# A change to a kernel

A Trainium2 kernel in Tile. Each change is traced through the code before it is run; then its result is given, and at the end why.

## The inputs

From the reference program:

~~~python
D_MODEL = 1024
BATCH = 1
SEQ = 256
DEPTH = 1
HEAD_DIM = 64
MIX_W = D_MODEL // 2
N_BRANCH = 3
POOL_WINDOWS = (2, 4, 8, 16)
POOL_GROUPS = len(POOL_WINDOWS)
POOL_GC = MIX_W // POOL_GROUPS
NSA_HEADS = MIX_W // HEAD_DIM
NSA_KV_GROUPS = 2
NSA_HPG = NSA_HEADS // NSA_KV_GROUPS
CMP_LEN = 32
CMP_STRIDE = 16
CMP_HID = 4 * HEAD_DIM
SEL_LEN = 64
N_SEL = 16
WINDOW = 512
FOX_HEADS = MIX_W // HEAD_DIM
Q_BLOCK = 128
N_EXPERTS = 32
TOP_K = 4
D_FF = D_MODEL
SWIGLU_LIMIT = 7.0
SWIGLU_ALPHA = 1.702
MOE_BLOCK = 256
LN_EPS = 1e-5
NEG_INF = -1e30
SCALE = HEAD_DIM ** -0.5
ALPHA = (2 * DEPTH) ** 0.25
BETA = (8 * DEPTH) ** -0.25
FORGET_BIAS_LO = 1.0
FORGET_BIAS_HI = 6.0
SPLIT_SIZES = (
    MIX_W,
    NSA_HEADS * HEAD_DIM,
    N_BRANCH * 2 * NSA_KV_GROUPS * HEAD_DIM,
    N_BRANCH * NSA_HEADS,
    3 * FOX_HEADS * HEAD_DIM,
    FOX_HEADS,
    N_BRANCH * D_MODEL,
)
SPLIT_IDX = tuple(sum(SPLIT_SIZES[:i + 1]) for i in range(len(SPLIT_SIZES) - 1))
def setup_inputs(seed: int = 0) -> dict:
    key = jax.random.key(seed)
    ks = jax.random.split(key, 24)
    L, D = DEPTH, D_MODEL
    def nrm(k, shape, scale):
        return jax.random.normal(k, shape, jnp.float32) * scale
    b_in = nrm(ks[2], (L, IN_WIDTH), 0.02)
    b_in = b_in.at[:, FOX_F_OFFSET:FOX_F_OFFSET + FOX_HEADS].add(
        jnp.linspace(FORGET_BIAS_LO, FORGET_BIAS_HI, FOX_HEADS))
    return {
        'x': nrm(ks[0], (BATCH, SEQ, D), 1.0),
        'w_in': nrm(ks[1], (L, D, IN_WIDTH), D ** -0.5),
        'b_in': b_in,
        'pool_w': nrm(ks[3], (L, POOL_GROUPS, POOL_GC, POOL_GC), POOL_GC ** -0.5),
        'pool_b': nrm(ks[4], (L, POOL_GROUPS, POOL_GC), 0.02),
        'pool_scale': 1.0 + nrm(ks[5], (L, MIX_W), 0.02),
        'cmp_pos': nrm(ks[6], (L, 2, CMP_LEN, HEAD_DIM), 0.02),
        'cmp_w1': nrm(ks[7], (L, 2, CMP_LEN * HEAD_DIM, CMP_HID), (CMP_LEN * HEAD_DIM) ** -0.5),
        'cmp_b1': nrm(ks[8], (L, 2, CMP_HID), 0.02),
        'cmp_w2': nrm(ks[9], (L, 2, CMP_HID, HEAD_DIM), CMP_HID ** -0.5),
        'cmp_b2': nrm(ks[10], (L, 2, HEAD_DIM), 0.02),
        'w_up': nrm(ks[11], (L, N_BRANCH, MIX_W, D), MIX_W ** -0.5),
        'w_o': nrm(ks[12], (L, D, D), BETA * D ** -0.5),
        'ln1_g': 1.0 + nrm(ks[13], (L, D), 0.02),
        'ln1_b': nrm(ks[14], (L, D), 0.02),
        'router_w': nrm(ks[15], (L, D, N_EXPERTS), D ** -0.5),
        'router_b': nrm(ks[16], (L, N_EXPERTS), 0.01),
        'moe_w1': nrm(ks[17], (L, N_EXPERTS, D, 2 * D_FF), D ** -0.5),
        'moe_b1': nrm(ks[18], (L, N_EXPERTS, 2 * D_FF), 0.02),
        'moe_w2': nrm(ks[19], (L, N_EXPERTS, D_FF, D), BETA * D_FF ** -0.5),
        'moe_b2': nrm(ks[20], (L, N_EXPERTS, D), 0.02),
        'ln2_g': 1.0 + nrm(ks[21], (L, D), 0.02),
        'ln2_b': nrm(ks[22], (L, D), 0.02),
    }
def setup_inputs(seed=0):
    import zlib
    import numpy as np
    out = dict(_drawn_inputs(seed))
    spreads = {}
    factors = {'pool_b': 3.627,
     'pool_scale': 4.145,
     'cmp_pos': 21.538,
     'cmp_b1': 8.0,
     'cmp_b2': 8.0,
     'router_b': 3.544,
     'moe_b1': 8.0,
     'moe_b2': 6.374,
     'ln2_g': 7.588,
     'ln2_b': 7.797}
    for name, (base, spread) in spreads.items():
        noise = np.random.default_rng([zlib.crc32(name.encode()), seed]).standard_normal(out[name].shape)
        drawn = base * np.exp(spread * noise) if base else spread * noise
        out[name] = __import__('jax').numpy.asarray(drawn.astype(out[name].dtype))
    for name, factor in factors.items():
        out[name] = (out[name] * factor).astype(out[name].dtype)
    return out
~~~

## The kernel

This version passes the check below. Parts that the changes do not touch are left out, as marked.

~~~python
from contextlib import ExitStack
import numpy as np
import concourse.bass as bass
import concourse.tile as tile
from concourse import mybir
from concourse.bass import ds
from concourse._compat import with_exitstack
F32 = mybir.dt.float32
F32R = mybir.dt.float32r
BF = mybir.dt.bfloat16
I32 = mybir.dt.int32
U32 = mybir.dt.uint32
AF = mybir.ActivationFunctionType
OP = mybir.AluOpType
AX = mybir.AxisListType
PSUM = bass.MemoryType.PSUM
D = 1024
T = 256
E = 32
FF = 1024
K = 4
SLOTS = 64
ALPHA = 2.0 ** 0.25
EPS = 1e-5
NEG = -1e30
NA = 8
NB = 8
NC = 5
WARM_X = 24, 3, 3, 3, 14
WARM_R = 3, 10, 8
SUMS = 8
MID = 13
LIMIT = 7.0
C_GM = 3360
class Pinned:
    def __init__(self, tc, engine):
        self.tc, self.engine = tc, engine
    def __getattr__(self, name):
        f = getattr(self.engine, name)
        return lambda *a, **k: self.tc.keep_in_program_order(f(*a, **k))
@with_exitstack
def hybrid(ctx: ExitStack, tc: tile.TileContext, A, out, dbg=None):
    nc = tc.nc
    PE, DVE, ACT = Pinned(tc, nc.tensor), Pinned(tc, nc.vector), Pinned(tc, nc.scalar)
    GPS = Pinned(tc, nc.gpsimd)
    A = {n: a[0] for n, a in A.items()}
    def dump(name, src):
        if dbg and name in dbg:
            nc.gpsimd.dma_start(dbg[name], src)
    ring_a = ctx.enter_context(tc.tile_pool(name="ring_a", bufs=NA, side="left"))
    consts = ctx.enter_context(tc.tile_pool(name="consts", bufs=1, side="left"))
# ... lines 52 to 54 left out
    def new_w():
        r = order[turn[0] % len(order)]
        turn[0] += 1
        return rings[r].tile([128, 2048], F32, name="w")
    def load_w(src, k, c):
        v = new_w()[:, :k * c].rearrange("p (k c) -> p k c", k=k)
        i = nc.sync.dma_start(v, src)
        if 'c' in rings:
            tc.keep_in_program_order(i)
        return v
    def split(hi, lo, src, copy=nc.vector.tensor_copy, sub=nc.vector):
        copy(hi, src)
        return sub.tensor_tensor(lo, src, hi.bitcast(F32), op=OP.subtract).ins
    def mm3(p, a, b, first, last, pe=nc.tensor, **kw):
        ah, al = a
        bh, bl = b
        pe.matmul(p, ah, bh, start=first, stop=False, **kw)
        pe.matmul(p, ah, bl, start=False, stop=False, **kw)
        pe.matmul(p, al, bh, start=False, stop=last, **kw)
    ident = consts.tile([128, 128], F32, name="ident")
    ident_b = consts.tile([128, 128], BF, name="ident_b")
    iota_e = consts.tile([128, E], F32, name="iota_e")
    nc.gpsimd.iota(iota_e, pattern=[[1, E]], base=0, channel_multiplier=0,
                   allow_small_or_imprecise_dtypes=True)
    iota_s = consts.tile([128, SLOTS], F32, name="iota_s")
    nc.gpsimd.iota(iota_s, pattern=[[1, SLOTS]], base=1, channel_multiplier=0,
                   allow_small_or_imprecise_dtypes=True)
    before = consts.tile([128, 128], BF, name="before")
    ones_b = consts.tile([128, 128], BF, name="ones_b")
    nc.vector.memset(ones_b, 1.0)
    eps_c = consts.tile([128, 1], F32, name="eps_c")
    nc.vector.memset(eps_c, EPS)
    rws = consts.tile([128, 2, 8, E], F32, name="rws")
    rw, rwg = rws[:, 0], rws[:, 1]
    rb = consts.tile([1, E], F32, name="rb")
    cnts = consts.tile([1, E + 1], I32, name="cnts")
    rbg = cnts[:, :E].bitcast(F32)
    b1T = consts.tile([128, 16, E], F32, name="b1T")
    x1 = consts.tile([128, 2, D], F32, name="x1")
    def statistics(st):
        mv = lp.tile([128, 2], F32, name="bn_mv", bufs=2)
        DVE.bn_aggr(mv, st)
        rs = lp.tile([128, 1], F32, name="rstd", bufs=2)
        ACT.activation(rs, mv[:, 1:2], AF.Sqrt, bias=eps_c, scale=1.0)
        return mv[:, 0:1], rs
    mx = ExitStack()
    lp = ctx.enter_context(tc.tile_pool(name="late", bufs=1, side="right"))
    xp = ctx.enter_context(tc.tile_pool(name="ring_x", bufs=2, side="right", reuse_waits="tile"))
    lw = ExitStack()
    wp = lw.enter_context(tc.tile_pool(name="latew", bufs=1, side="right", reuse_waits="tile"))
    ps = mx.enter_context(tc.tile_pool(name="mixps", bufs=2, space=PSUM))
    ex = ExitStack()
    mp = ex.enter_context(tc.tile_pool(name="early", bufs=1, side="left"))
    mf = ex.enter_context(tc.tile_pool(name="earlyf", bufs=1, side="left"))
    wk = ex.enter_context(tc.tile_pool(name="earlywk", bufs=2, side="left"))
    jp = wk.tile([128, 128], F32, name="jp", tag="pu")
    nc.gpsimd.iota(jp, pattern=[[1, 128]], base=0, channel_multiplier=-1,
                   allow_small_or_imprecise_dtypes=True)
    nc.vector.tensor_scalar(ident, jp, 0.0, None, op0=OP.is_equal)
    nc.vector.tensor_scalar(ident_b, jp, 0.0, None, op0=OP.is_equal)
    nc.vector.tensor_scalar(before, jp, 0.0, None, op0=OP.is_gt)
    def mm_tile(cols=256):
        return ps.tile([128, 512], F32, name="mm", bufs=3)[:, :cols]
# ... lines 118 to 123 left out
    def win(*cols):
        w = new_w().rearrange("p (k c) -> p k c", k=8)
        o = 0
        for c0, c1 in cols:
            nc.sync.dma_start(w[:, :, o:o + c1 - c0], wr[:, :, c0:c1])
            o += c1 - c0
        return w
    rows = mp.tile([128, 128], F32, name="rows")
    nc.vector.memset(rows, 0.0)
    nrow = [0]
    def put_rows(src, n):
        r = nrow[0]
        nc.sync.dma_start(rows[r:r + n, :src.shape[-1]], src)
        nrow[0] += n
        return r
    def seg(a, b):
        return A['b_in'][a:b].rearrange("(r c) -> r c", c=128)
    def win_tile():
        return new_w().rearrange("p (k c) -> p k c", k=8)
    def win_part(w, o, c0):
        nc.sync.dma_start(w[:, :, o:o + 128], wr[:, :, c0:c0 + 128])
    w_cmp, w_kd, w_vd = win_tile(), win_tile(), win_tile()
    wgf = mp.tile([128, 8, 32], F32, name="wgf", tag="s1")
    R_A = put_rows(seg(0, 1792), 14)
    win_part(w_cmp, 0, 1024)
    R_POS = put_rows(A['cmp_pos'].rearrange("v (j l) d -> (v j) (l d)", l=2), 32)
    win_part(w_cmp, 128, 1152)
    nrow[0] = 64
    R_F = put_rows(seg(1816, 2840), 8)
    win_part(w_kd, 0, 1280)
    R_G = put_rows(seg(C_GM, C_GM + 3072), 24)
    win_part(w_kd, 128, 1536)
    R_GF = put_rows(A['b_in'][3352:3360].unsqueeze(0), 1)
# ... lines 157 to 160 left out
    R_PB = put_rows(A['pool_b'], 4)
    R_PS = put_rows(A['pool_scale'].rearrange("(r c) -> r c", c=128), 4)
# ... lines 163 to 165 left out
    R_L = put_rows(A['ln1_g'].rearrange("(r c) -> r c", c=128), 8)
    put_rows(A['ln1_b'].rearrange("(r c) -> r c", c=128), 8)
    bv = mf.tile([128, 768], F32, name="bv")
# ... lines 169 to 172 left out
    jp2 = wk.tile([128, T], F32, name="jp2", tag="u")
    nc.gpsimd.iota(jp2, pattern=[[1, T]], base=0, channel_multiplier=-1,
                   allow_small_or_imprecise_dtypes=True)
    negb = mf.tile([128, 128], BF, name="negb")
    nc.vector.tensor_scalar(negb, jp, 0.0, NEG, op0=OP.is_gt, op1=OP.mult)
    tri = mp.tile([128, T], F32, name="tri")
    nc.vector.tensor_scalar(tri, jp2, 0.0, -1.0, op0=OP.is_ge, op1=OP.mult)
    cval = wk.tile([128, 256], F32, name="cval", tag="u")
    nc.gpsimd.iota(cval, pattern=[[-128, 2], [0, 8], [16, 16]], base=31, channel_multiplier=-1,
                   allow_small_or_imprecise_dtypes=True)
    cneg = mp.tile([128, 256], BF, name="cneg")
    nc.vector.tensor_scalar(cneg, cval, 0.0, NEG, op0=OP.is_gt, op1=OP.mult)
    cok = mp.tile([128, 256], F32, name="cok")
    nc.vector.tensor_scalar(cok, cval, 0.0, None, op0=OP.is_le)
    bval = mp.tile([128, 8], F32, name="bval")
    nc.gpsimd.iota(bval, pattern=[[-16, 8]], base=0, channel_multiplier=1,
                   allow_small_or_imprecise_dtypes=True)
    blk = mp.tile([128, 8], F32, name="blk")
    nc.vector.tensor_scalar(blk, bval, 0.0, None, op0=OP.is_ge)
    blk2 = mp.tile([128, 8], F32, name="blk2")
    nc.vector.tensor_scalar(blk2, bval, 16.0, None, op0=OP.is_lt)
    nc.vector.tensor_tensor(blk, blk, blk2, op=OP.mult)
    cnt = mp.tile([128, 16], F32, name="cnt")
    nc.gpsimd.iota(cnt, pattern=[[1, 16]], base=1, channel_multiplier=0,
                   allow_small_or_imprecise_dtypes=True)
    rcnt = mp.tile([128, 16], F32, name="rcnt")
    nc.vector.reciprocal(rcnt, cnt)
    warm_p = ps.tile([128, 512], F32, name="sc", bufs=2)[:, :128]
    def warm0(n):
        for i in range(n):
            PE.matmul(warm_p, ones_b, ones_b, start=(i == 0), stop=(i == n - 1))
    def split_pair(w, k):
        return [w[:, v].rearrange("p (k c) -> p k c", k=k) for v in range(2)]
    def hi_lo(k):
        return split_pair(wp.tile([128, 2, 1024], F32R, name="ws", bufs=3), k)
    xh = xp.tile([128, 8, T], F32R, name="xh", tag="w")
    xl = xp.tile([128, 8, T], F32R, name="xl", tag="w")
# ... lines 210 to 222 left out
    bc = lp.tile([128, 128], F32, name="bc")
    bch = lp.tile([128, 24], F32, name="bch")
    def turn_rows(h, pe, dve):
        r = slice(h * 64, (h + 1) * 64)
        p = mm_tile(64)
        pe.transpose(p, rows[r], ident[r, r])
        dve.tensor_copy(bc[:, r], p)
    def col(r):
        return bc[:, r:r + 1]
    def fm(w, c0, parts=None, pe=None, p=None):
        hi, lo = parts or hi_lo(8)
        if not parts:
# ... lines 235 to 244 left out
        return p
    def tokmajor(w, c0, n, dst, bias, pe=nc.tensor):
        q = 1024 // n
        parts = []
# ... lines 249 to 258 left out
    hps = ps.tile([128, 256], F32, name="hps", tag="pv", bufs=1)
    kwin = []
    DVE.tensor_tensor(w0[1], w_cmp[:, :, 0:128], w0[0].bitcast(F32), op=OP.subtract)
    w1 = hi_lo(8)
    split(*w1, w_cmp[:, :, 128:256], ACT.copy, DVE)
    cmp_p = [fm(None, 0, w0, PE, ps.tile([128, 512], F32, name="ptp", bufs=2)[:, :256])]
    kd_parts = [None, None]
    def kd_split(br):
        kd_parts[br] = hi_lo(8)
        split(*kd_parts[br], w_kd[:, :, br * 128:(br + 1) * 128], ACT.copy, DVE)
    kd_split(0)
    turn_rows(0, PE, DVE)
    cmp_p.append(fm(None, 0, w1, PE, ps.tile([128, 512], F32, name="ptp", bufs=2)[:, :256]))
    kd_split(1)
    for i in range(2):
        p = cmp_p[i]
        kw = mp.tile([128, 16, 2, 16], F32, name=f"kwin{i}", tag="kv2", bufs=2)
        nc.gpsimd.memset(kw, 0.0)
        for g in range(2):
            k2 = wk.tile([128, T], F32, name="k2", tag="u")
# ... lines 279 to 290 left out
    nc3 = mf.tile([72, T], BF, name="nc3")
    nc.gpsimd.memset(nc3, 0.0)
    kd = []
    for br in range(2):
        p = fm(None, 0, kd_parts[br])
        kt = mp.tile([128, 2, T], F32, name=f"kd{br}")
# ... lines 297 to 304 left out
    gt = mp.tile([128, 2, 24], F32, name="gt")
    lf = mp.tile([128, 2, 8], F32, name="lf")
    wgh = mp.tile([128, 8, 32], F32R, name="wgh")
    wgl = mp.tile([128, 8, 32], F32R, name="wgl")
# ... lines 309 to 312 left out
    zT = mp.tile([32, T], F32, name="zT")
    nc.scalar.activation(zT, p, AF.Identity, bias=bc[:32, R_GF:R_GF + 1], scale=1.0)
    vd = mp.tile([128, 2, 2, 128], F32, name="vd")
# ... lines 316 to 320 left out
    z = mp.tile([128, 2, 32], F32, name="z")
# ... lines 322 to 325 left out
    a = mp.tile([128, 2, 8], F32, name="fabs")
# ... lines 327 to 330 left out
    for _ in tok:
        pass
    def cmp_load(j2):
        return [load_w(A['cmp_w1'][i].rearrange("(j p) h -> p j h", p=128)[:, j2 * 8:(j2 + 1) * 8, :], 8, 256)
                for i in range(2)]
    def cmp_mm(ws, j2):
        for j in range(8):
            for i in range(2):
                jj = j2 * 8 + j
                o = jj % 2 * 64 + i * 32
                nc.tensor.matmul(hps[o:o + 32, :], kwin[i][:, jj], ws[i][:, j, :], start=(jj < 2), stop=(jj > 13))
    qn = mp.tile([128, 4, T], F32, name="qn")
# ... lines 343 to 350 left out
    nr = wk.tile([40, T], F32, name="nr", tag="u")
# ... lines 352 to 355 left out
    ys = {}
    def y_tiles(n):
        ys[n] = split_pair(wp.tile([128, 2, 1024], F32R, name="ys", bufs=2), 4)
        return ys[n]
    nc.sync.dma_start(bv[:, 256:768], A['b_in'][2840:3352].partition_broadcast(128))
    cb1 = mp.tile([64, 256], F32, name="cb1")
    for i in range(2):
        nc.sync.dma_start(cb1[i * 32:(i + 1) * 32, :], A['cmp_b1'][i].partition_broadcast(32))
    cw2 = mp.tile([128, 2, 2, 64], F32, name="cw2")
    for i in range(2):
        nc.sync.dma_start(cw2[:, i], A['cmp_w2'][i].rearrange("(k p) d -> p k d", p=128))
    cb2 = mp.tile([128, 64], F32, name="cb2")
# ... lines 368 to 371 left out
    pw = mp.tile([128, 4, 128], F32, name="pw")
    nc.sync.dma_start(pw, A['pool_w'].rearrange("g c d -> c g d"))
    y_tiles(0)
    gate = [wp.tile([128, T], F32, name=f"gate{j}") for j in range(8)]
    mg = [wp.tile([128, T], F32, name=f"mg{j}") for j in range(8)]
    qf = mf.tile([128, 4, T], F32, name="qf")
    kf = mf.tile([128, 4, T], F32, name="kf")
    vf = mf.tile([128, 2, 512], F32, name="vf")
# ... lines 380 to 394 left out
    def pool_units():
        yh, yl = ys[0]
        sums = []
        for gi in range(4):
# ... lines 399 to 401 left out
            u = wk.tile([128, T], F32, name="pu", bufs=2)
            nc.scalar.activation(u, p, AF.Identity, bias=col(R_A + gi), scale=1.0)
            s = u
            for lv in range(gi + 1):
                sh = 1 << lv
                s2 = wk.tile([128, T], F32, name="us", bufs=4)
# ... lines 408 to 420 left out
    def pool_out(gi, s, yh, yl):
        p = mm_tile(256)
        nc.tensor.matmul(p, pw[:, gi, :], s, start=True, stop=True)
        yf = wk.tile([128, T], F32, name="yf", tag="u")
        nc.vector.tensor_scalar(yf, p, col(R_PB + gi), col(R_PS + gi), op0=OP.add, op1=OP.mult)
        split(yh[:, gi], yl[:, gi], yf)
    def gate_units(n):
        for c in range(4):
            w = win((C_GM + n * 1024 + c * 256, C_GM + n * 1024 + (c + 1) * 256))
            for i in range(2):
                p = fm(w, i * 128)
                j = c * 2 + i
                nc.scalar.activation(gate[j], p, AF.Tanh, bias=bch[:, n * 8 + j:n * 8 + j + 1], scale=0.5)
                if pending:
                    pending.pop()()
                yield
    def load_up(n, h):
        return load_w(A['w_up'][n].rearrange("(k p) d -> p k d", p=128)[:, :, h * 512:(h + 1) * 512], 4, 512)
# ... lines 439 to 460 left out
    def stream_b():
        yield from fox_units()
        yield from pool_units()
        yield from gate_units(0)
        yield from up_units(0)
        done.append(0)
        yield from gate_units(1)
    def cmp_steps():
        hb = wk.tile([64, 256], F32, name="hb", tag="u")
        hu = wk.tile([64, 256], F32, name="hu", tag="pu")
# ... lines 471 to 473 left out
        h3 = wk.tile([64, 256], F32, name="h3", tag="u")
# ... lines 475 to 480 left out
        w2k = mp.tile([128, 2, 2, 64], F32, name="w2k", tag="s1")
# ... lines 482 to 487 left out
        hT = mp.tile([128, 2, 64], F32, name="hT")
# ... lines 489 to 491 left out
        hv = mp.tile([128, 2, 2, 4, 16], F32, name="hv")
# ... lines 493 to 501 left out
        kcb = mp.tile([128, 2, 2, 16], F32, name="kcb")
        nc.vector.memset(kcb, 0.0)
        for hp in range(2):
# ... lines 505 to 507 left out
        vcs = mp.tile([128, 64], F32, name="vcs")
# ... lines 509 to 514 left out
        sp = ps.tile([128, 512], F32, name="sc", bufs=2)[:, :256]
# ... lines 516 to 521 left out
        cm = mp.tile([128, 16], F32, name="cm")
        nc.vector.tensor_reduce(cm, sp3, axis=AX.X, op=OP.max)
        cp = mp.tile([128, 16, 16], F32, name="cp")
        nc.vector.tensor_tensor(cp, sp3, cm.unsqueeze(2).to_broadcast([128, 16, 16]), op=OP.subtract)
        nc.scalar.activation(cp, cp, AF.Exp, scale=0.125)
        cs = mp.tile([128, 16], F32, name="cs")
        nc.vector.tensor_reduce(cs, cp, axis=AX.X, op=OP.add)
# ... lines 529 to 532 left out
        nc.gpsimd.tensor_tensor(cp, cp, cs.unsqueeze(2).to_broadcast([128, 16, 16]), op=OP.mult)
# ... lines 534 to 539 left out
    vcb = mp.tile([128, 8, 64], F32, name="vcb", tag="kv2", bufs=2)
    ptc = mp.tile([128, T], F32, name="ptc")
    gt4 = gt.rearrange("p t (h b) -> p t h b", b=3)
    COLS = (slice(0, 128), slice(128, 384))
    def score(q, kk, gates, fox):
        S = [ps.tile([128, 512], F32, name="sc", bufs=2) for _ in range(2)]
        P = [wk.tile([128, 384], F32, name="P", bufs=4) for _ in range(2)]
# ... lines 547 to 551 left out
        for hp in range(2):
# ... lines 553 to 559 left out
        nm = wk.tile([128, 2, 2], F32, name="nmx", bufs=4)
        sm = wk.tile([128, 2, 2], F32, name="smx", bufs=4)
        for hp in range(2):
# ... lines 563 to 565 left out
        for hp in range(2):
# ... lines 567 to 572 left out
        for hp in range(2):
# ... lines 574 to 579 left out
    def turn_p(P):
        PT = []
        for hp in range(2):
            tp = ps.tile([128, 512], F32, name="ptp", bufs=2)[:, :384]
            for b in range(3):
                nc.tensor.transpose(tp[:, b * 128:(b + 1) * 128], P[hp][:, b * 128:(b + 1) * 128], ident)
            pt = wk.tile([128, 384], F32, name="PT", bufs=2)
            nc.scalar.copy(pt, tp)
            PT.append(pt)
        return PT
    def pv(yps, PT, vv, first):
        for t in range(2):
            for hp in range(2):
                nc.tensor.matmul(yps[hp * 64:(hp + 1) * 64, t * 128:], vv(t, hp), PT[hp][:, 256 * t:256 + 128 * t],
                                 start=(first and t == 0), stop=False, skip_group_check=True)
    def stream_a():
# ... lines 596 to 604 left out
        def sc(job):
            n, i, br = job
            if n == 1:
                return score(qn[:, i], kd[br][:, i // 2], gt4[:, :, 2 * i:2 * i + 2, br + 1], None)
            return score(qf[:, i], kf[:, i], None, 2 * i)
        P = sc(jobs[0])
        yield
        yield
        for m, (n, i, br) in enumerate(jobs):
            Pn = sc(jobs[m + 1]) if m + 1 < len(jobs) else None
            yield
            PT = turn_p(P)
            yield
            if br == 0:
                yps = ps.tile([128, T], F32, name="yps", tag="pv", bufs=1)
# ... lines 620 to 633 left out
            P = Pn
    sel8 = mf.tile([72, 8], BF, name="sel8")
# ... lines 636 to 639 left out
    def units(n):
        for _ in range(n):
            next(b)
# ... lines 643 to 647 left out
    for _ in stream_a():
        next(b, None)
    ex.close()
    for v in 'bd':
        rings[v] = ctx.enter_context(tc.tile_pool(name=f"ring_{v}", bufs=NB // 2, side="left", reuse_waits="tile"))
    turn[0] = 0
    order[:] = ['b'] * 4 + ['a'] * 4 + ['d'] * 4 + ['a'] * (NA - 4)
    for _ in b:
        pass
    for _ in up_units(1):
        pass
    for _ in gate_units(2):
# ... lines 660 to 668 left out
    for dt in up_units(2, wu):
        mgh.append(wp.tile([128, T], F32R, name="mgh", tag=f"gate{dt}"))
        mgl.append(wp.tile([128, T], F32R, name="mgl", tag=f"mg{dt - 1}") if dt else
                   lp.tile([128, 1024], F32R, name="mgl", tag="ext")[:, :T])
        nc.scalar.mul(mgh[dt], mg[dt], 0.5)
        nc.vector.scalar_tensor_tensor(mgl[dt], mg[dt], 0.5, mgh[dt].bitcast(F32), op0=OP.mult, op1=OP.subtract)
    wos = {}
    def wo_split(k, copy, sub):
        wos[k] = [v.rearrange("p k c -> p (k c)") for v in (y_tiles(3) if k in (0, 1, 4, 5) else hi_lo(1))]
        split(*wos[k], wo[k // 2][:, k % 2], copy, sub)
    def wo_mm(p, t, k, h, first, last, pe=nc.tensor, part=slice(0, 512)):
        s = slice(t * 128, (t + 1) * 128)
        hs = slice(h * 512 + part.start, h * 512 + part.stop)
        mm3(p[h][:, part], (mgh[k][:, s], mgl[k][:, s]), [v[:, hs] for v in wos[k]], first, last, pe, skip_group_check=True)
    stats1 = [lp.tile([128, 4, 6], F32, name=f"stats{t}") for t in range(2)]
    def residual(p, t, h, part=slice(0, 512)):
        c = x1[:, t, h * 512 + part.start:h * 512 + part.stop]
        DVE.scalar_tensor_tensor(c, c, ALPHA, p[h][:, part], op0=OP.mult, op1=OP.add)
    def bn1(t, h, q):
        c = h * 2 + q
        DVE.bn_stats(stats1[t][:, c, :], x1[:, t, c * 256:(c + 1) * 256])
    def center(t, h, s):
        v = x1[:, t, h * 512:(h + 1) * 512]
        DVE.tensor_scalar(v, v, s[0], s[1], op0=OP.subtract, op1=OP.mult)
    def gain(t, h, v, eng=DVE):
        c = slice(h * 512, (h + 1) * 512)
        x = x1[:, t, c]
        eng.tensor_tensor(x, x, gb[:, v, c], op=(OP.mult, OP.add)[v])
    def norm1(t, h, s):
        c = slice(h * 512, (h + 1) * 512)
        v = x1[:, t, c]
        DVE.scalar_tensor_tensor(v, v, s[0], gb[:, 0, c], op0=OP.subtract, op1=OP.mult)
        DVE.scalar_tensor_tensor(v, v, s[1], gb[:, 1, c], op0=OP.mult, op1=OP.add)
    p0 = [mm_tile(512) for _ in range(2)]
    p1 = [ps.tile([128, 512], F32, name="sc", bufs=2) for _ in range(2)]
    for k in range(8):
        wo_split(k, nc.scalar.copy, nc.gpsimd if k in (0, 2) else nc.vector)
# ... lines 706 to 710 left out
    ext = lp.tile([128, 1024], F32, name="ext")
    G = lp.tile([128, 2, E], F32, name="G")
    M = lp.tile([128, 2, E], BF, name="M")
    rk = lp.tile([128, 2, E], F32, name="rk")
    tops, hots = [], []
    def turn_x1(t, p, kq):
        for j in range(4):
            k = kq * 4 + j
            PE.transpose(p[:, j * 128:(j + 1) * 128], x1[:, t, k * 128:(k + 1) * 128], ident)
    def logits(p, xT, kq, w, b):
        for k in range(kq * 4, kq * 4 + 4):
            PE.matmul(p, xT[:, k], w[:, k, :], start=(k == 0), stop=False)
        if kq:
            PE.matmul(p, ident[0:1, 0:1].to_broadcast([1, 128]), b, start=False, stop=True)
    def choose(p, t):
        top = lp.tile([128, 8], F32, name="top", bufs=2)
        DVE.max(top, p)
        ix = lp.tile([128, 8], U32, name="ix", bufs=2)
        DVE.max_index(ix, top, p)
        tops.append(top)
        return ix
    def chosen(ix, t):
        oh = lp.tile([128, K, E], F32, name="oh", bufs=2)
        DVE.tensor_tensor(oh, iota_e[:, None, :].to_broadcast([128, K, E]),
                          ix[:, :K].unsqueeze(2).to_broadcast([128, K, E]), op=OP.is_equal)
        with nc.allow_low_precision("zeros and ones"):
            DVE.tensor_reduce(M[:, t, :], oh.rearrange("p k e -> p e k"), axis=AX.X, op=OP.add)
        hots.append(oh)
    def rank(p, t):
        PE.matmul(p, before, M[:, t], start=True, stop=(t == 0))
        if t:
            PE.matmul(p, ones_b, M[:, 0], start=False, stop=True)
        return p
    def ranked(p, t):
        DVE.scalar_tensor_tensor(rk[:, t], p, 1.0, M[:, t], op0=OP.add, op1=OP.mult)
    S = ext[:, 768:1024].rearrange("p (t x s) -> p t x s", t=2, x=2)
    def slots(src, ts, dve=nc.vector):
        n = src.shape[-1]
        sh = [128, ts.stop - ts.start, n, SLOTS]
        return dve.tensor_tensor(S[:, ts, :n], src.unsqueeze(3).to_broadcast(sh),
                                 iota_s[:, None, None, :].to_broadcast(sh), op=OP.is_equal).ins
    def gather(p, t, ks, n, pe=nc.tensor):
        c = n * SLOTS
        for j, k in enumerate(ks):
            i = pe.matmul(p[:, j * c:(j + 1) * c], x1[:, t, k * 128:(k + 1) * 128],
                          S[:, t, :n].rearrange("p x s -> p (x s)"),
                          start=(t == 0 and j == 0), stop=(t == 1 and k == ks[-1]), skip_group_check=True)
        return i.ins
    ACT.activation(lp.tile([128, 1], F32, name="sq0"), eps_c, AF.Sqrt)
# ... lines 760 to 788 left out
    late2 = ctx.enter_context(tc.tile_pool(name="late2", bufs=1, side="right", reuse_waits="tile"))
    t2, t1 = [late2.tile([128, 2048], F32, name=v) for v in ("t2", "t1")]
    ring_c = ctx.enter_context(tc.tile_pool(name="ring_c", bufs=NC, side="right", reuse_waits="tile"))
# ... lines 792 to 798 left out
    ps = ctx.enter_context(tc.tile_pool(name="moeps", bufs=1, space=PSUM, reuse_waits="tile"))
    def u_tile():
        return ps.tile([128, 512], F32, name="u", bufs=2)
    def acc_tile(t, h):
        return ps.tile([128, 512], F32, name=f"acc{t}{h}")
    def h_tile(c):
        return ps.tile([128, 512], F32, name=f"h{c}")
    def warm(n):
        for i in range(n):
            PE.matmul(acc[0][0][:, :128], ones_b, ones_b, start=(i == 0), stop=(i == n - 1))
    acc = [[acc_tile(0, h) for h in range(2)], None]
# ... lines 810 to 813 left out
    ident_a = lp.tile([128, 128], F32, name="ident_a")
    nc.gpsimd.tensor_scalar(ident_a, ident, ALPHA, None, op0=OP.mult)
    def residuals():
        for t in range(2):
            for h in range(2):
                PE.matmul(acc[t][h], ident_a, x1[:, t, h * 512:(h + 1) * 512], start=False, stop=False,
                                 skip_group_check=True)
# ... lines 821 to 834 left out
    xg = [t2[:, b * 512:(b + 1) * 512].rearrange("p (k s) -> p k s", k=8) for b in range(2)]
    xg.append(rws.rearrange("p v k e -> p (v k e)").rearrange("p (k s) -> p k s", k=8))
    HALF = [range(h * 4, h * 4 + 4) for h in range(2)]
    def spread(e, h, p, copy):
        for x in range(2):
            i = copy(xg[(e + x) % 3][:, h * 4:h * 4 + 4], p.rearrange("p (k x s) -> p k x s", k=4, x=2)[:, :, x])
        return i.ins
# ... lines 842 to 864 left out
    dump('rk', rk)
    last_dve = slots(rk[:, 1:2, 0:2], slice(1, 2), DVE)
    for c in range(2):
        last_pe = gather(pg[c], 1, HALF[c], 2, PE)
        last_act = spread(0, c, pg[c], ACT.copy)
    hs = t1[:, :1024]
    hT = t1[:, 1024:].rearrange("p (j h s) -> p j h s", j=8, h=2)
    wblk = t1[:, 1024:1536]
    a_main = t2[:, 1024:1536].rearrange("p (j s) -> p j s", j=8)
    ys = t2[:, 1536:]
    rows2 = lp.tile([16, 128], F32, name="rows2")
    for v, name in enumerate(('ln2_g', 'ln2_b')):
        tc.keep_in_program_order(nc.sync.dma_start(rows2[v * 8:(v + 1) * 8], A[name].rearrange("(r c) -> r c", c=128)))
    w1v = A['moe_w1'].rearrange("e (k p) f -> e p k f", p=128)
    w2v = A['moe_w2'].rearrange("e (q p r) d -> e p q r d", p=128, r=2)
    def pair(v, j):
        return v[:, j // 2 * 256:(j // 2 + 1) * 256].rearrange("p (c r) -> p r c", r=2)[:, j % 2]
    def gates_and_counts():
        for t in range(2):
            top, oh = tops[t], hots[t]
            nm = lp.tile([128, 1], F32, name="rnm", bufs=2)
            nc.vector.tensor_scalar(nm, top[:, 0:1], -1.0, None, op0=OP.mult)
            ge = lp.tile([128, K], F32, name="ge", bufs=2)
            gs = lp.tile([128, 1], F32, name="gs", bufs=2)
# ... lines 889 to 898 left out
        nc.vector.tensor_reduce(cnts[:, E:], p, axis=AX.X, op=OP.max)
    def find(e, h, p):
        for t in range(2):
            gather(p, t, HALF[h], 2, PE)
        spread(e, h, p, nc.scalar.copy)
    def find_one(src, dst):
        slots(src, slice(0, 2))
        p = u_tile()
        for t in range(2):
            gather(p, t, range(8), 1)
        nc.scalar.copy(dst, p.rearrange("p (k s) -> p k s", k=8))
    SG = ext[:, 512:768].rearrange("p (t d s) -> p t d s", t=2, d=2)
    def weigh(gsrc, x):
        for t in range(2):
            nc.gpsimd.tensor_tensor(SG[:, t], S[:, t, x:x + 1].to_broadcast([128, 2, SLOTS]),
                                    gsrc[:, t].unsqueeze(2).to_broadcast([128, 2, SLOTS]), op=OP.mult)
    def turn_slots(buf, p):
        gT = ext[:, buf * T:(buf + 1) * T]
        for t in range(2):
            PE.transpose(p[:, t * 128:(t + 1) * 128], SG[:, t].rearrange("p d s -> p (d s)"), ident)
        nc.scalar.copy(gT, p[:, :T])
        return gT
    def gemm1(xg, w1):
        hp = [h_tile(c) for c in range(2)]
        for k, c, half in w1.order:
            PE.matmul(hp[c][half * 64:(half + 1) * 64], xg[:, k],
                             w1(k, half * 2 + c), start=(k == 0), stop=(k == 7), skip_group_check=True)
        nc.scalar.copy(hs[:, :512], hp[0])
        nc.vector.tensor_copy(hs[:, 512:], hp[1])
    class Weights:
        def __init__(self, e, one=False):
            self.e, self.one = e, one
            self.order = ([(k, c, half) for c in range(2) for half in range(2) for k in range(8)] if one else
                          [(k, c, half) for k in range(8) for c in range(2) for half in range(2)])
        def block(self, name, k, c):
            cs = slice(c * 512, (c + 1) * 512)
            if name == 'moe_w1':
                src = A[name][ds(self.e, 1), k * 128:(k + 1) * 128, cs]
            else:
                src = w2v[ds(self.e, 1), :, k // 2, k % 2, cs]
            nc.sync.dma_start(wblk, src.rearrange("e p f -> p (e f)"))
            return wblk
    class First(Weights):
        def load(self):
            self.w = [load_w(w1v[self.e][:, k:k + 1, :], 1, 2048) for k in range(8)]
            return self
        def __call__(self, k, c):
            if self.one:
                return self.block('moe_w1', k, c)
            return self.w[k][:, 0, c * 512:(c + 1) * 512]
    class Second(Weights):
        def load(self):
            self.w = [load_w(w2v[self.e][:, q], 2, 1024) for q in range(4)]
            return self
        def __call__(self, k, c):
            if self.one:
                return self.block('moe_w2', k, c)
            return self.w[k // 2][:, k % 2, c * 512:(c + 1) * 512]
    def act_steps(bias, a, g=None, banks=None):
        bv = bias.rearrange("p (h j) -> p j h", h=2)
        pieces = [slice(q * 4, (q + 1) * 4) for q in range(2)]
        js = slice(0, 8)
        if g is not None:
            js = slice(2 * g, 2 * g + 2)
            pieces = [js]
        for i, piece in enumerate(pieces):
            n = piece.stop - piece.start
            p = (banks[i] if banks else u_tile())[:, :n * 128]
            for j in range(n):
                PE.transpose(p[:, j * 128:(j + 1) * 128], pair(hs, piece.start + j), ident)
            nc.vector.tensor_tensor(hT[:, piece], p.rearrange("p (j h s) -> p j h s", j=n, h=2),
                                    bv[:, piece, :].unsqueeze(3).to_broadcast([128, n, 2, SLOTS]), op=OP.add)
        yield
        gate, up = hT[:, js, 0, :], hT[:, js, 1, :]
        nc.vector.tensor_scalar(gate, gate, LIMIT, None, op0=OP.min)
        sg = hs[:, js.start * 128:js.start * 128 + (js.stop - js.start) * 64].rearrange("p (j s) -> p j s", s=64)
        nc.scalar.activation(sg, gate, AF.Sigmoid, scale=1.702)
        nc.vector.tensor_scalar(up, up, LIMIT, -LIMIT, op0=OP.min, op1=OP.max)
        nc.vector.tensor_tensor(sg, sg, gate, op=OP.mult)
        nc.vector.scalar_tensor_tensor(a[:, js], up, 1.0, sg, op0=OP.add, op1=OP.mult)
    def act(*args, **kw):
        for _ in act_steps(*args, **kw):
            pass
        return args[1]
    def gemm2(a, w2):
        yp = u_tile()
        for k, c, half in w2.order:
            if c == 0:
                PE.matmul(yp[half * 64:(half + 1) * 64, :], a[:, k], w2(k, half),
                                 start=(k == 0), stop=(k == 7), skip_group_check=True)
        nc.scalar.copy(ys, yp)
    def scatter(gT, first=False):
        for t in range(2):
            for half in range(2):
                r = slice(half * 64, (half + 1) * 64)
                PE.matmul(acc[t][half], gT[r, t * 128:(t + 1) * 128], ys[r, :],
                                 start=first, stop=False,
                                 skip_group_check=True)
    def gated_biases(b2r):
        p = u_tile()[:E, :T]
        for t in range(2):
            PE.transpose(p[:, t * 128:(t + 1) * 128], G[:, t, :], ident)
        GT = lp.tile([E, T], F32, name="GT")
        nc.vector.tensor_copy(GT, p)
        for t in range(2):
            for h in range(2):
                PE.matmul(acc[t][h], GT[:, t * 128:(t + 1) * 128], b2r[:, h * 512:(h + 1) * 512],
                                 start=False, stop=False, skip_group_check=True)
    def overflow():
        most = nc.values_load(cnts[0:1, E:E + 1], min_val=0, max_val=T)
        with tc.If(most > SLOTS):
            with tc.For_i(0, E, 1) as ei:
                ce = nc.values_load(cnts[0:1, ds(ei, 1)], min_val=0, max_val=T)
                with tc.If(ce > SLOTS):
                    be = lp.tile([128, 16], F32, name="be")
                    nc.vector.tensor_copy(be.unsqueeze(2), b1T[:, :, ds(ei, 1)])
                    gev = lp.tile([128, 2, 1], F32, name="gev")
                    nc.vector.tensor_copy(gev, G[:, :, ds(ei, 1)])
                    rke = lp.tile([128, 2, 1], F32, name="rke")
                    nc.vector.tensor_copy(rke, rk[:, :, ds(ei, 1)])
                    for _ in range(1, T // SLOTS):
                        nc.vector.tensor_scalar(rke, rke, float(SLOTS), None, op0=OP.subtract)
                        find_one(rke, xg[0])
                        weigh(gev, 0)
                        gT = turn_slots(0, u_tile())
                        gemm1(xg[0], First(ei, True))
                        a = act(be, xg[1])
                        gemm2(a, Second(ei, True))
                        scatter(gT)
            slots(rk[:, :, MID + 1:MID + 3], slice(0, 2))
            for h in range(2):
                find(MID + 1, h, u_tile())
    def norm_rows():
        gb2 = new_w().rearrange("p (r c) -> p r c", c=128)
        for q in range(4):
            p = u_tile()
            for j in range(4):
                r = q * 4 + j
                nc.tensor.matmul(p[:, j * 128:(j + 1) * 128], ident[:16, r:r + 1].to_broadcast([16, 128]), rows2,
                                 start=(j == 0), stop=(j == 3), skip_group_check=True)
            nc.scalar.copy(gb2[:, q * 4:(q + 1) * 4], p.rearrange("p (j c) -> p j c", j=4))
        return [gb2[:, i * 8:(i + 1) * 8].rearrange("p r c -> p (r c)") for i in range(2)]
    def gates(e):
        return G[:, :, e:e + 1]
    prev = gT = late = None
    for e in range(E - 1):
        buf, odd = e % 2, e % 2 == 1
        if e == E - 3:
            g2, b2 = norm_rows()
        w1 = First(e).load()
        if 0 < e < E - 2:
            w2 = Second(e - 1).load()
        if e == SUMS:
            b2r = new_w()[:E, :D]
            nc.sync.dma_start(b2r, A['moe_b2'])
        if e:
            weigh(gates(e), buf)
            if odd:
                slots(rk[:, :, e + 1:e + 3], slice(0, 2))
        gemm1(xg[e % 3], w1)
        if e == 0:
            p = u_tile()
            for c in range(4):
                PE.transpose(p[:, c * 128:(c + 1) * 128], pair(b1r, c), ident)
# ... lines 1063 to 1069 left out
        elif e < E - 2:
# ... lines 1071 to 1092 left out
            if e == E - 3:
                scatter(*late)
                gemm2(a, Second(e).load())
        else:
            a = act(b1T[:, :, e], a_main)
            scatter(prev[1])
            gT = turn_slots(buf, u_tile())
            weigh(gates(E - 1), 1)
            gTn = turn_slots(1 - buf, u_tile())
            gemm2(a, Second(e).load())
        prev = (a, gT)
        if e == MID:
            scatter(*late)
            late = None
            overflow()
    banks = [h_tile(c) for c in range(2)]
    for g in range(4):
        hp = banks[g % 2][:, g // 2 * 256:(g // 2 + 1) * 256]
        for k2 in range(2):
            w = new_w().rearrange("p (k h c) -> p k h c", k=4, h=2)
            for h in range(2):
                nc.sync.dma_start(w[:, :, h], w1v[E - 1][:, k2 * 4:(k2 + 1) * 4, h * FF + g * 256:h * FF + (g + 1) * 256])
            for k in range(4):
                for h in range(2):
                    PE.matmul(hp[h * 64:(h + 1) * 64], xg[(E - 1) % 3][:, k2 * 4 + k], w[:, k, h],
                              start=(k2 == k == 0 and g < 2), stop=(k2 == 1 and k == 3), skip_group_check=True)
            if k2 == 0:
                if g:
                    act(b1T[:, :, E - 1], a_main, g - 1)
                else:
                    scatter(prev[1])
        nc.scalar.copy(hs[:, g * 256:(g + 1) * 256], hp)
    act(b1T[:, :, E - 1], a_main, 3)
    a, gT = a_main, gTn
    st = [lp.tile([128, 8, 6], F32, name=f"st{t}") for t in range(2)]
    cuts = [0, 256, 512, 768, 896, 1024]
    def add_columns(c0, c1):
        b = c0 // 512
        cb = slice(c0 % 512, c0 % 512 + c1 - c0)
        for t in range(2):
            PE.matmul(acc[t][b][:, cb], gT[:, t * 128:(t + 1) * 128], ys[:, cb], start=False, stop=True,
                      skip_group_check=True)
        for q in range(c0 // 128, c1 // 128):
            for t in range(2):
                nc.vector.bn_stats(st[t][:, q], acc[t][b][:, q % 4 * 128:(q % 4 + 1) * 128])
    before_last = None
    for c0, c1 in zip(cuts, cuts[1:]):
        w = new_w()[:, :8 * (c1 - c0)].rearrange("p (k c) -> p k c", k=8)
        for r in range(2):
            nc.sync.dma_start(w[:, r::2], w2v[E - 1][:, :, r, c0:c1])
        yp = u_tile()[:, :c1 - c0]
        for k in range(4):
            for h in range(2):
                PE.matmul(yp[h * 64:(h + 1) * 64], a[:, h * 4 + k], w[:, h * 4 + k],
                          start=(k == 0), stop=(k == 3), skip_group_check=True)
        nc.scalar.copy(ys[:, c0 % 512:c0 % 512 + c1 - c0], yp)
        if before_last:
            add_columns(*before_last)
        before_last = (c0, c1)
    add_columns(*before_last)
    ov = out[0].rearrange("(t p) d -> p t d", p=128)
    stats = [statistics(st[t]) for t in range(2)]
    nm = lp.tile([128, 1], F32, name="nm")
    def norm2(t, h, tail=None):
        (mu, rs), c = stats[t], slice(h * 512, (h + 1) * 512)
        d = x1[:, t, c]
        out_q = nc.sync
# ... lines 1160 to 1169 left out
    def scales():
        for _, rs in stats:
            DVE.reciprocal(rs, rs)
        DVE.scalar_tensor_tensor(nm, stats[0][0], -1.0, stats[0][1], op0=OP.mult, op1=OP.mult)
# ... lines 1174 to 1177 left out
_INS = ['x', 'w_in', 'b_in', 'pool_w', 'pool_b', 'pool_scale', 'cmp_pos', 'cmp_w1', 'cmp_b1', 'cmp_w2', 'cmp_b2',
        'w_up', 'w_o', 'ln1_g', 'ln1_b', 'router_w', 'router_b', 'moe_w1', 'moe_b1', 'moe_w2', 'moe_b2',
        'ln2_g', 'ln2_b']
_OUTS = [((1, T, D), 'float32')]
def kernel(**inputs):
# ... lines 1183 to 1186 left out
    for name in _INS:
        a = np.ascontiguousarray(inputs[name])
        arrays[f"in_{name}_dram"] = a
        args[name] = nc.dram_tensor(f"in_{name}_dram", a.shape, mybir.dt.from_np(a.dtype), kind="ExternalInput").ap()
    o = nc.dram_tensor("out_0_dram", _OUTS[0][0], F32, kind="ExternalOutput").ap()
# ... lines 1192 to 1196 left out
~~~

## The check

Each version is built for the chip and then run in the instruction-level simulator with its race detector on. The run must end, and the outputs must be finite and agree with the reference within bounds. A version can fail by a data race, a semaphore race, a deadlock, NaN or inf, wrong values, a read of memory that it has not written, or a refusal by the build. The simulator fills memory that was never written with NaN and refuses most reads of bytes that still belong to an earlier tile. Tile gives a tile its slot at its first write; tiles of one tag take their slots in the order in which the code first writes them, while other ready work may be reordered; a deadlock over slots is found when the kernel is built.

## Change 1, to the kernel above

~~~diff
--- before.py
+++ after.py
@@ -29,7 +29,6 @@
 WARM_X = 24, 3, 3, 3, 14
 WARM_R = 3, 10, 8
 SUMS = 8
-MID = 13
 LIMIT = 7.0
 C_GM = 3360
 class Pinned:
@@ -869,7 +868,7 @@
         last_act = spread(0, c, pg[c], ACT.copy)
     hs = t1[:, :1024]
     hT = t1[:, 1024:].rearrange("p (j h s) -> p j h s", j=8, h=2)
-    wblk = t1[:, 1024:1536]
+    wblk = rws.rearrange("p v k e -> p (v k e)")
     a_main = t2[:, 1024:1536].rearrange("p (j s) -> p j s", j=8)
     ys = t2[:, 1536:]
     rows2 = lp.tile([16, 128], F32, name="rows2")
@@ -912,10 +911,13 @@
         for t in range(2):
             nc.gpsimd.tensor_tensor(SG[:, t], S[:, t, x:x + 1].to_broadcast([128, 2, SLOTS]),
                                     gsrc[:, t].unsqueeze(2).to_broadcast([128, 2, SLOTS]), op=OP.mult)
-    def turn_slots(buf, p):
+    def weigh_last(gsrc):
+        for x in range(2):
+            nc.gpsimd.tensor_tensor(S[:, :, x], S[:, :, 1], gsrc.to_broadcast([128, 2, SLOTS]), op=OP.mult)
+    def turn_slots(buf, p, src=SG):
         gT = ext[:, buf * T:(buf + 1) * T]
         for t in range(2):
-            PE.transpose(p[:, t * 128:(t + 1) * 128], SG[:, t].rearrange("p d s -> p (d s)"), ident)
+            PE.transpose(p[:, t * 128:(t + 1) * 128], src[:, t].rearrange("p d s -> p (d s)"), ident)
         nc.scalar.copy(gT, p[:, :T])
         return gT
     def gemm1(xg, w1):
@@ -954,12 +956,41 @@
             if self.one:
                 return self.block('moe_w2', k, c)
             return self.w[k // 2][:, k % 2, c * 512:(c + 1) * 512]
+    class Last:
+        def load(self):
+            self.w1 = [load_w(w1v[E - 1][:, k:k + 1, :], 1, 2048) for k in range(6)]
+            for c in range(2):
+                w = new_w().rearrange("p (k h c) -> p k h c", k=2, h=2)
+                for h in range(2):
+                    self.start(w[:, :, h], w1v[E - 1][:, 6:, h * FF + c * 512:h * FF + (c + 1) * 512])
+                self.w1.append(w)
+            self.w2 = [load_w(w2v[E - 1][:, q], 2, 1024) for q in range(3)]
+            w = new_w().rearrange("p (k c) -> p k c", k=2)
+            for c in range(2):
+                h = "p r (h c) -> p r h c"
+                self.end = self.start(w.rearrange(h, h=2)[:, :, :, c * 256:(c + 1) * 256],
+                                      w2v[E - 1][:, 3].rearrange(h, h=2)[:, :, :, c * 256:(c + 1) * 256])
+            self.w2.append(w)
+            return self
+        @staticmethod
+        def start(*a):
+            return tc.keep_in_program_order(nc.sync.dma_start(*a)).ins
+        def first(self, hp, k, c):
+            for h in range(2):
+                w = self.w1[k][:, 0, (h * 2 + c) * 512:(h * 2 + c + 1) * 512] if k < 6 else self.w1[6 + c][:, k - 6, h]
+                PE.matmul(hp[c][h * 64:(h + 1) * 64], xg[(E - 1) % 3][:, k], w,
+                          start=(k == 0), stop=(k == 7), skip_group_check=True)
+        def second(self, yp, j, c):
+            for h in range(2):
+                PE.matmul(yp[c][h * 64:(h + 1) * 64, :256], a_main[:, j],
+                          self.w2[j // 2][:, j % 2, h * 512 + c * 256:h * 512 + (c + 1) * 256],
+                          start=(j == 0), stop=(j == 7), skip_group_check=True)
     def act_steps(bias, a, g=None, banks=None):
         bv = bias.rearrange("p (h j) -> p j h", h=2)
         pieces = [slice(q * 4, (q + 1) * 4) for q in range(2)]
         js = slice(0, 8)
         if g is not None:
-            js = slice(2 * g, 2 * g + 2)
+            js = slice(4 * g, 4 * g + 4)
             pieces = [js]
         for i, piece in enumerate(pieces):
             n = piece.stop - piece.start
@@ -1004,8 +1035,9 @@
             for h in range(2):
                 PE.matmul(acc[t][h], GT[:, t * 128:(t + 1) * 128], b2r[:, h * 512:(h + 1) * 512],
                                  start=False, stop=False, skip_group_check=True)
-    def overflow():
-        most = nc.values_load(cnts[0:1, E:E + 1], min_val=0, max_val=T)
+    def overflow(loads):
+        with tc.issue_after(loads):
+            most = nc.values_load(cnts[0:1, E:E + 1], min_val=0, max_val=T)
         with tc.If(most > SLOTS):
             with tc.For_i(0, E, 1) as ei:
                 ce = nc.values_load(cnts[0:1, ds(ei, 1)], min_val=0, max_val=T)
@@ -1020,14 +1052,11 @@
                         nc.vector.tensor_scalar(rke, rke, float(SLOTS), None, op0=OP.subtract)
                         find_one(rke, xg[0])
                         weigh(gev, 0)
-                        gT = turn_slots(0, u_tile())
+                        gT = turn_slots(2, u_tile())
                         gemm1(xg[0], First(ei, True))
-                        a = act(be, xg[1])
+                        a = act(be, xg[0])
                         gemm2(a, Second(ei, True))
                         scatter(gT)
-            slots(rk[:, :, MID + 1:MID + 3], slice(0, 2))
-            for h in range(2):
-                find(MID + 1, h, u_tile())
     def norm_rows():
         gb2 = new_w().rearrange("p (r c) -> p r c", c=128)
         for q in range(4):
@@ -1053,6 +1082,8 @@
             nc.sync.dma_start(b2r, A['moe_b2'])
         if e:
             weigh(gates(e), buf)
+            if e == E - 2:
+                weigh_last(gates(E - 1))
             if odd:
                 slots(rk[:, :, e + 1:e + 3], slice(0, 2))
         gemm1(xg[e % 3], w1)
@@ -1094,62 +1125,51 @@
                 scatter(*late)
                 gemm2(a, Second(e).load())
         else:
+            gT = turn_slots(buf, u_tile())
+            scatter(prev[1])
+            gTn = turn_slots(1 - buf, u_tile(), S)
             a = act(b1T[:, :, e], a_main)
+            w2 = Second(e).load()
+            last = Last().load()
+            overflow(last.end)
+            gemm2(a, w2)
+        prev = (a, gT)
+    banks = [h_tile(c) for c in range(2)]
+    for k in range(6):
+        for c in range(2):
+            last.first(banks, k, c)
+        if k == 1:
             scatter(prev[1])
-            gT = turn_slots(buf, u_tile())
-            weigh(gates(E - 1), 1)
-            gTn = turn_slots(1 - buf, u_tile())
-            gemm2(a, Second(e).load())
-        prev = (a, gT)
-        if e == MID:
-            scatter(*late)
-            late = None
-            overflow()
-    banks = [h_tile(c) for c in range(2)]
-    for g in range(4):
-        hp = banks[g % 2][:, g // 2 * 256:(g // 2 + 1) * 256]
-        for k2 in range(2):
-            w = new_w().rearrange("p (k h c) -> p k h c", k=4, h=2)
+    for c in range(2):
+        for k in (6, 7):
+            last.first(banks, k, c)
+        if c:
+            nc.vector.tensor_copy(hs[:, 512:], banks[1])
+        else:
+            nc.scalar.copy(hs[:, :512], banks[0])
+    steps = [act_steps(b1T[:, :, E - 1], a_main, c) for c in range(2)]
+    for c in range(2):
+        next(steps[c])
+        for _ in steps[c]:
+            pass
+    yp = [h_tile(c) for c in range(2)]
+    for j in range(6):
+        for c in range(2):
+            last.second(yp, j, c)
+    st = [lp.tile([128, 4, 6], F32, name=f"st{t}") for t in range(2)]
+    for c in range(2):
+        cs = slice(c * 256, (c + 1) * 256)
+        for j in (6, 7):
+            last.second(yp, j, c)
+        nc.scalar.copy(ys[:, cs], yp[c][:, :256])
+        for t in range(2):
             for h in range(2):
-                nc.sync.dma_start(w[:, :, h], w1v[E - 1][:, k2 * 4:(k2 + 1) * 4, h * FF + g * 256:h * FF + (g + 1) * 256])
-            for k in range(4):
-                for h in range(2):
-                    PE.matmul(hp[h * 64:(h + 1) * 64], xg[(E - 1) % 3][:, k2 * 4 + k], w[:, k, h],
-                              start=(k2 == k == 0 and g < 2), stop=(k2 == 1 and k == 3), skip_group_check=True)
-            if k2 == 0:
-                if g:
-                    act(b1T[:, :, E - 1], a_main, g - 1)
-                else:
-                    scatter(prev[1])
-        nc.scalar.copy(hs[:, g * 256:(g + 1) * 256], hp)
-    act(b1T[:, :, E - 1], a_main, 3)
-    a, gT = a_main, gTn
-    st = [lp.tile([128, 8, 6], F32, name=f"st{t}") for t in range(2)]
-    cuts = [0, 256, 512, 768, 896, 1024]
-    def add_columns(c0, c1):
-        b = c0 // 512
-        cb = slice(c0 % 512, c0 % 512 + c1 - c0)
-        for t in range(2):
-            PE.matmul(acc[t][b][:, cb], gT[:, t * 128:(t + 1) * 128], ys[:, cb], start=False, stop=True,
-                      skip_group_check=True)
-        for q in range(c0 // 128, c1 // 128):
-            for t in range(2):
-                nc.vector.bn_stats(st[t][:, q], acc[t][b][:, q % 4 * 128:(q % 4 + 1) * 128])
-    before_last = None
-    for c0, c1 in zip(cuts, cuts[1:]):
-        w = new_w()[:, :8 * (c1 - c0)].rearrange("p (k c) -> p k c", k=8)
-        for r in range(2):
-            nc.sync.dma_start(w[:, r::2], w2v[E - 1][:, :, r, c0:c1])
-        yp = u_tile()[:, :c1 - c0]
-        for k in range(4):
+                r = slice(h * 64, (h + 1) * 64)
+                PE.matmul(acc[t][h][:, cs], gTn[r, t * 128:(t + 1) * 128], ys[r, cs],
+                          start=False, stop=True, skip_group_check=True)
+        for t in range(2):
             for h in range(2):
-                PE.matmul(yp[h * 64:(h + 1) * 64], a[:, h * 4 + k], w[:, h * 4 + k],
-                          start=(k == 0), stop=(k == 3), skip_group_check=True)
-        nc.scalar.copy(ys[:, c0 % 512:c0 % 512 + c1 - c0], yp)
-        if before_last:
-            add_columns(*before_last)
-        before_last = (c0, c1)
-    add_columns(*before_last)
+                nc.vector.bn_stats(st[t][:, h * 2 + c], acc[t][h][:, cs])
     ov = out[0].rearrange("(t p) d -> p t d", p=128)
     stats = [statistics(st[t]) for t in range(2)]
     nm = lp.tile([128, 1], F32, name="nm")
~~~

### Trace

1. The diff, hunk by hunk.
 - `MID` goes.
 - `wblk` moves from `t1[:, 1024:1536]` to all 512 columns of `rws`, which are also `xg[2]`.
 - `weigh_last` multiplies gates into both halves of `S`. `turn_slots` gains `src`.
 - `Last` loads expert 31: 8 tiles of `moe_w1`, 4 of `moe_w2`.
 - `act_steps` with `g` now takes four j instead of two.
 - `overflow(loads)` reads the count under `tc.issue_after`, uses buffer 2 of `ext`, writes `a` into `xg[0]`, and no longer rebuilds S and xg.
 - `weigh_last` is called at e=30.
 - The e=30 branch is reordered and holds the overflow; the MID block goes.
 - The tail uses h0 and h1 twice, and `st` becomes [128, 4, 6].

2. `wblk`. rws is 2·8·32 = 512 floats per partition, so [128, 512] fits each block. Does anything still need xg[2]? Overflow now runs only at e=30. 29%3=2, 30%3=0, 31%3=1. xg[2] was last read at e=29, and expert 31 sits in xg[1]. Router weights were already overlaid by xg[2] in the earlier code. The bytes are dead, and reuse goes through one tracked tile.

3. When is expert 31 gathered? `slots(rk[:, :, e + 1:e + 3], ...)` runs at odd e, and at e=29 it fills S for 30 and 31. `spread` for expert 30 writes xg[0] and xg[1] together. The call to `find` in the loop is in omitted lines of the `e < E - 2` branch. The old e=30 branch is printed whole and has no find, yet the old tail read `xg[(E - 1) % 3]`. So both tiles were filled before e=30, and overwriting S then loses no gather.

4. `weigh_last`. Trip x=0: S[:, :, 0] = S[:, :, 1]·G31. Trip x=1: S[:, :, 1] in place. Shapes are [128, 2, 64], the gate [128, 2, 1] broadcast, all SBUF on GpSimd. Does x=0 destroy expert 30's slots too early? `weigh(gates(e), buf)` with buf=0 precedes it and has put them, gated, into SG. On GpSimd each core serves its own 16 partitions, so no cross-partition read arises. The result has both d halves equal, as SG did.

5. ext layout: 0:256 and 256:512 are the gT buffers, 512:768 SG, 768:1024 S. At e=30, `turn_slots(0)` writes 0:256 from SG; `scatter(prev[1])` reads buffer 1 (expert 29) and ys, which gemm2 at e=29 filled; then `turn_slots(1, ..., S)` writes 256:512. The write follows the read in program order, so Tile orders it.
 In the overflow, `turn_slots(2, ...)` writes 512:768, which is SG itself. Does it clobber its own source? Both transposes put SG into PSUM p first, and the copy depends on p. The next pass's weigh waits for scatter's reads. Buffers 0 and 1 survive.

6. Overflow state. find_one writes S and xg[0]: S was consumed by gTn's transposes, xg[0] by gemm1(30). `act(be, xg[0])` writes after that pass's gemm1 read xg[0] and before gemm2 reads it. hs and hT are free because `act(b1T[:, :, e], a_main)` is complete. a_main is untouched, and ys (expert 29) was already scattered. `gemm2(a, w2)` then rewrites ys. The removed find/slots rebuild has no later reader.

7. Can the loads starve? The conditional is one unit, and gemm2(30) and the GEMMs of expert 31 reuse tags and tiles of its body, so they come after it, while issue_after puts the SP count load behind `last.end`. Thus 4 tiles of w2(30) and 12 of Last must hold slots together: 16, plus gb2, live to the end. Slots: a 8, b 4, d 4, c 5, x 2 = 23, so 17 fit in total.
 Per ring? The final `order` is in omitted lines. If it is a cycle of 23 with each ring at its capacity: after gb2 come 8+4+4+8+4+12 = 40 allocations by the printed lines; the live window is numbers 25 to 40 after gb2, residues 2 to 17 mod 23. Residue 0 is gb2's, outside the window, so every ring fits. The w1(30) and older tiles are freed by gemms before the overflow. With another order this cannot be formed; nothing printed shows a cycle of waits.

8. Other engines' count loads get no edge to SP, and the condition waits only on cnts, which is filled long before. SP issues all the loads, then joins. No loop back to PE work behind the condition appears.

9. `Last` indices. k<6: columns (h·2+c)·512, as `w1(k, half * 2 + c)`. For k=6, 7: tile 6+c is 2·2·512 = 2048, source h·1024+c·512, the same columns. The fourth w2 tile is filled by c=0, 1 in columns c·256 of each half h: all 1024 covered. `self.start` returns `.ins` of a pinned instruction, the form used by `return i.ins`.

10. First GEMM: h=0 writes partitions 0:64, h=1 64:128 of bank c, start at k=0. Per the Trainium skill, a start clears bits only in the quadrants written, so the halves do not clear each other. Every element gets k=0..7. Scatter(prev[1]) after k=1 reads ys of expert 30 and gT in 0:256: correct.

11. act_steps. c=0: js 0:4, `pair(hs, 0..3)` covers hs 0:512, p is 512 wide, sg writes hs 0:256 after those transposes. c=1: js 4:8, hs 512:1024, sg 512:768. No overlap with unread data. a_main[:, 0:8] is complete before `second`; j maps to row q·256+2p+r with q=j//2, r=j%2, as in pair.

12. Tail. `yp` reuses tags h0 and h1 after the copies of `banks`; bufs=1, the old tiles have no later reader. yp[c][:, :256] is wholly written. ys[:, cs] for half h holds output column h·512+c·256, matching acc[t][h][:, cs]; gTn rows of either half hold the same weights. c=1's matmuls share banks with c=0's bn_stats; Tile serializes two engines on one bank. st index h·2+c takes 0..3, four equal groups of 256, each written before bn_aggr.

13. Removing MID. `late` is no longer scattered and cleared at e=13; the lines that consume it in the middle are omitted. The e=29 line `scatter(*late)` still drains the last one. Other rounds follow the same unprinted flow, so nothing printed drops or doubles an expert. A further use of MID in omitted lines cannot be seen.

14. Weighing. No write before a needed read, unwritten read or wrong index was found. The riskiest new access is the set of 16 weight tiles held across the conditional; it closes by 17 of 23 slots and by the residue count, with the ring order unseen. Next is `weigh_last` over S, closed by the weigh before it and the absence of a find at e=30. The forecast is a pass, with a slot deadlock as the remaining risk.

Verdict before the run: it passes the check (chance of passing: 83 in 100).

### Result

The version passed the check. It also gave the right result on a Trainium2 chip.

## Why change 1 passed

A near version failed with a data race:

~~~text
PsumBankConflict: PSUM bank conflict (core 0): PE WRITE(acc00_3279) and the earlier PE WRITE(acc00_3279) both use PSUM bank 0, partitions 0-31, and nothing orders them: the earlier instruction is PE instruction #4457 and engine PE is only synchronized with PE instructions through #4452. PSUM collision: two Tensor Engine matmuls from different row tiles (stationary operands at SBUF partitions 0 and 64, tiling mode 64x128) write the same PSUM bank quadrant (partitions 0-127 and 0-127) without ordering. The PE array runs different row tiles of one tiling mode concurrently; on trn2 this is NRT error 1004 (PSUM_COLLISION) at 4 or more fp32 columns per matmul and silently wrong sums at 1-2 columns [cut]
~~~

From that version to this one (the hunks that bear on the fault; 5 others are left out):

~~~diff
--- before.py
+++ after.py
@@ -982,7 +983,6 @@
         def second(self, yp, j, c):
             for h in range(2):
-                w = (self.w2[j // 2][:, j % 2, c * 512 + h * 256:c * 512 + (h + 1) * 256] if j < 4 else
-                     self.w2[2 + c][:, j - 4, h * 256:(h + 1) * 256])
-                PE.matmul(yp[c][h * 64:(h + 1) * 64, :256], a_main[:, j], w,
+                PE.matmul(yp[c][h * 64:(h + 1) * 64, :256], a_main[:, j],
+                          self.w2[j // 2][:, j % 2, h * 512 + c * 256:h * 512 + (c + 1) * 256],
                           start=(j == 0), stop=(j == 7), skip_group_check=True)
     def act_steps(bias, a, g=None, banks=None):
@@ -1152,27 +1153,22 @@
         for _ in steps[c]:
             pass
-    gT = gTn
     yp = [h_tile(c) for c in range(2)]
+    for j in range(6):
+        for c in range(2):
+            last.second(yp, j, c)
+    st = [lp.tile([128, 4, 6], F32, name=f"st{t}") for t in range(2)]
     for c in range(2):
-        for j in range(4):
+        cs = slice(c * 256, (c + 1) * 256)
+        for j in (6, 7):
             last.second(yp, j, c)
-    st = [lp.tile([128, 2, 6], F32, name=f"st{t}") for t in range(2)]
-    def add_columns(c):
-        for t, h in ((0, 0), (1, 1), (0, 1), (1, 0)):
-            r, cs = slice(h * 64, (h + 1) * 64), slice(h * 256, (h + 1) * 256)
-            PE.matmul(acc[t][c][:, cs], gT[r, t * 128:(t + 1) * 128], ys[r, c * 256:(c + 1) * 256],
-                      start=False, stop=True, skip_group_check=True)
-        for t in range(2):
-            nc.vector.bn_stats(st[t][:, c], acc[t][c])
-    for j in range(4, 8):
-        last.second(yp, j, 0)
-    nc.scalar.copy(ys[:, :256], yp[0][:, :256])
-    for j in (4, 5):
-        last.second(yp, j, 1)
-    add_columns(0)
-    for j in (6, 7):
-        last.second(yp, j, 1)
-    nc.scalar.copy(ys[:, 256:], yp[1][:, :256])
-    add_columns(1)
+        nc.scalar.copy(ys[:, cs], yp[c][:, :256])
+        for t in range(2):
+            for h in range(2):
+                r = slice(h * 64, (h + 1) * 64)
+                PE.matmul(acc[t][h][:, cs], gTn[r, t * 128:(t + 1) * 128], ys[r, cs],
+                          start=False, stop=True, skip_group_check=True)
+        for t in range(2):
+            for h in range(2):
+                nc.vector.bn_stats(st[t][:, h * 2 + c], acc[t][h][:, cs])
     ov = out[0].rearrange("(t p) d -> p t d", p=128)
     stats = [statistics(st[t]) for t in range(2)]
~~~

The weakest point is the tail's last scatter, where K=64 matmuls use stationary rows `r = slice(h * 64, (h + 1) * 64)`, so h=0 and h=1 are different row tiles. The line that keeps it right is `PE.matmul(acc[t][h][:, cs], gTn[r, t * 128:(t + 1) * 128], ys[r, cs],`: row tile h writes only `acc[t][h]`, a separate PSUM tile. For that, `second` takes columns `h * 512 + c * 256`, so half h of `yp[c]` belongs to bank h.

The near version took `c * 512 + h * 256`, and its `add_columns(c)` wrote `acc[t][c][:, cs]` from both halves. For c=0, `acc[0][0]` gets rows 0:64 from (0, 0) and rows 64:128 from (0, 1), in disjoint columns but the same bank and quadrants. The message names `acc00` and stationary partitions 0 and 64; in the printed lines only the (0, 1) matmul at c=0 writes `acc00` from partition 64, after (0, 0) wrote it from partition 0.

The rule is in the message and in the PSUM skill page: different row tiles may not write one bank at once, and queue order does not separate them. The Tile page asks for one PSUM tile per row tile. In the first kernel `scatter` follows it with `acc[t][half]`, and its `add_columns` uses full K=128 `gT`.

The trace in hindsight. The forecast was right. Step 12 came nearest: it states the column mapping "matching acc[t][h][:, cs]" but tests only TensorE against VectorE on a bank, never the two row tiles at partitions 0 and 64, which is where the near version broke. Step 7's numbers recount correctly (23 slots, 17 live, 40 allocations, residues 2 to 17), but its ring order was a guess. The pass shows that the build found no slot deadlock; it does not show which order is used. Steps 3 and 13 rested partly on left-out lines in the expert loop.

To carry over. When a change re-tiles K=64 matmuls that accumulate from both row halves, list for each PSUM bank the stationary start partitions that write it, because disjoint columns do not make two row tiles safe in one bank.
